# A change to a kernel

A Trainium2 kernel in Tile. Each change is traced through the code before it is run; then its result is given, and at the end why.

## The inputs

From the reference program:

~~~python
D_MODEL = 2048
BATCH = 1
SEQ = 256
DEPTH = 1
D_MIX = D_MODEL
W_ATTN = D_MIX // 4
W_CONV = D_MIX // 4
W_HGRN = D_MIX // 4
W_RET = D_MIX - W_ATTN - W_CONV - W_HGRN
HEAD_DIM = 64
N_ATTN_HEADS = W_ATTN // HEAD_DIM
N_KV_HEADS = 2
WINDOW = 128
ATTN_BLOCK = 128
CONV_WIDTH = 3
HGRN_HEADS = 4
HGRN_DK = W_HGRN // HGRN_HEADS
HGRN_DV = W_HGRN // HGRN_HEADS
HGRN_CHUNK = 64
RET_HEADS = 4
RET_DK = W_RET // RET_HEADS
RET_DV = W_RET // RET_HEADS
RET_CHUNK = 128
N_EXPERTS = 16
N_GROUPS = 4
EXPERTS_PER_GROUP = N_EXPERTS // N_GROUPS
TOP_K = 2
D_EXPERT = 1024
DEEPNORM_ALPHA = (2.0 * DEPTH) ** 0.25
DEEPNORM_BETA = (8.0 * DEPTH) ** -0.25
LN_EPS = 1e-5
HEAD_NORM_EPS = 1e-6
D_IN_PROJ = sum(SPLIT_SIZES)
SPLIT_POINTS = tuple(sum(SPLIT_SIZES[:i + 1]) for i in range(len(SPLIT_SIZES) - 1))
kernel_name = "hybrid_parallel_groups_deepnorm_grouped_moe"
_drawn_inputs = setup_inputs
def setup_inputs(seed: int = 0) -> dict:
    key = jax.random.key(seed)
    ks = jax.random.split(key, 21)
    f32 = jnp.float32
    def nrm(k, shape, scale):
        return jax.random.normal(k, shape, f32) * scale
    gamma0 = 1.0 - 2.0 ** (-5.0 - np.arange(RET_HEADS, dtype=np.float32))
    ret_logit0 = jnp.asarray(np.log(gamma0) - np.log1p(-gamma0), dtype=f32)
    return {
        "x": nrm(ks[0], (BATCH, SEQ, D_MODEL), 1.0),
        "emb_ln_g": 1.0 + nrm(ks[1], (D_MODEL,), 0.02),
        "emb_ln_b": nrm(ks[2], (D_MODEL,), 0.02),
        "w_in": nrm(ks[3], (DEPTH, D_MODEL, D_IN_PROJ), D_MODEL ** -0.5),
        "attn_sink": nrm(ks[4], (DEPTH, N_ATTN_HEADS), 0.5),
        "conv_w": nrm(ks[5], (DEPTH, CONV_WIDTH, W_CONV), CONV_WIDTH ** -0.5),
        "hgrn_lb": nrm(ks[6], (DEPTH, HGRN_HEADS * HGRN_DK), 1.0),
        "hgrn_norm_g": 1.0 + nrm(ks[7], (DEPTH, W_HGRN), 0.02),
        "ret_decay_logit": ret_logit0[None, None, :] + nrm(ks[8], (DEPTH, 2, RET_HEADS), 0.01),
        "ret_norm_g": 1.0 + nrm(ks[9], (DEPTH, W_RET), 0.02),
        "w_out": nrm(ks[10], (DEPTH, D_MIX, D_MODEL), D_MIX ** -0.5 * DEEPNORM_BETA),
        "ln1_g": 1.0 + nrm(ks[11], (DEPTH, D_MODEL), 0.02),
        "ln1_b": nrm(ks[12], (DEPTH, D_MODEL), 0.02),
        "router_w": nrm(ks[13], (D_MODEL, N_EXPERTS), D_MODEL ** -0.5),
        "router_b": nrm(ks[14], (N_EXPERTS,), 0.01),
        "w_gate": nrm(ks[15], (DEPTH, N_EXPERTS, D_MODEL, D_EXPERT), D_MODEL ** -0.5),
        "w_up": nrm(ks[16], (DEPTH, N_EXPERTS, D_MODEL, D_EXPERT), D_MODEL ** -0.5),
        "w_down": nrm(ks[17], (DEPTH, N_EXPERTS, D_EXPERT, D_MODEL), D_EXPERT ** -0.5 * DEEPNORM_BETA),
        "ln2_g": 1.0 + nrm(ks[18], (DEPTH, D_MODEL), 0.02),
        "ln2_b": nrm(ks[19], (DEPTH, D_MODEL), 0.02),
    }
def setup_inputs(seed=0):
    import zlib
    import numpy as np
    out = dict(_drawn_inputs(seed))
    spreads = {}
    factors = {'attn_sink': 92.786,
     'hgrn_norm_g': 23.752,
     'ret_norm_g': 30.106,
     'ln2_g': 22.852,
     'ln2_b': 23.417,
     'router_b': 4.002}
    for name, (base, spread) in spreads.items():
        noise = np.random.default_rng([zlib.crc32(name.encode()), seed]).standard_normal(out[name].shape)
        drawn = base * np.exp(spread * noise) if base else spread * noise
        out[name] = __import__('jax').numpy.asarray(drawn.astype(out[name].dtype))
    for name, factor in factors.items():
        out[name] = (out[name] * factor).astype(out[name].dtype)
    return out
~~~

## The kernel

This version passes the check below. Parts that the changes do not touch are left out, as marked.

~~~python
import math
from contextlib import ExitStack
import concourse.bass as bass
import concourse.tile as tile
from concourse import mybir
from concourse._compat import with_exitstack
from concourse.masks import make_identity
F32 = mybir.dt.float32
F32R = mybir.dt.float32r
BF16 = mybir.dt.bfloat16
I8 = mybir.dt.int8
AF = mybir.ActivationFunctionType
ALU = mybir.AluOpType
AX = mybir.AxisListType
PSUM = bass.MemoryType.PSUM
P = 128
S = 256
D = 2048
KD = D // P
NT = S // P
HEADS = 4
A_HEADS = 8
NE = 16
NG = 4
EG = 4
FE = 1024
CAP = 64
OVF_AT = 4
N_RING_0 = 3
N_RING_A = 11
N_RING_B = 2
N_RING = N_RING_0 + N_RING_A + N_RING_B
WINDOW = 128
LN_EPS = 1e-5
HN_EPS = 1e-6
ALPHA = 2.0 ** 0.25
_SPLIT = dict(a_q=512, a_k=128, a_v=128, c_b=512, c_c=512, c_h=512, g_q=512, g_zf=512, g_zb=512,
              g_i=512, g_o=512, r_q=512, r_k=512, r_v=512, r_g=512)
COL = {}
_o = 0
for _n, _w in _SPLIT.items():
    COL[_n] = _o
    _o += _w
Y_ATTN, Y_CONV, Y_HGRN, Y_RET = 0, 4, 8, 12
WARM = (12, 12, 3, 3, 22)
AHEAD = (3, 6, 9, 11, 14, 16, 19, 21, 24, 27, 29)
GATHER = {0: ((0, 2), (2, 2)), 2: ((4, 4),), 4: ((8, 4),), 6: ((12, 4),)}
def view(ap, offset, dims):
    return bass.AP(tensor=ap.tensor, offset=ap.offset + offset,
                   ap=[list(ap.ap[0])] + [list(d) for d in dims])
@with_exitstack
def encoder_kernel(ctx, tc, x, emb_ln_g, emb_ln_b, w_in, attn_sink, conv_w, hgrn_lb, hgrn_norm_g,
                   ret_decay_logit, ret_norm_g, w_out, ln1_g, ln1_b, router_w, router_b,
                   w_gate, w_up, w_down, ln2_g, ln2_b, out):
    nc = tc.nc
    V, A, G, T = nc.vector, nc.scalar, nc.gpsimd, nc.tensor
    const = ctx.enter_context(tc.tile_pool(name="const", bufs=1, side="left"))
    stat = ctx.enter_context(tc.tile_pool(name="stat", bufs=4, side="left"))
    acc_pool = ctx.enter_context(tc.tile_pool(name="ps_acc", bufs=4, space=PSUM))
    mix_ps = ctx.enter_context(tc.tile_pool(name="ps_mix", bufs=4, space=PSUM))
    def bank(name):
        return mix_ps.tile([P, 512], F32, name=name, tag="mix")
    def abank(name):
        return acc_pool.tile([P, 512], F32, name=name, tag="acc")
    w_cm = tc.tile_pool(name="wstage", bufs=1, side="left")
    wp = w_cm.__enter__()
    y_cm = tc.tile_pool(name="ypool", bufs=1, side="left")
    yp = y_cm.__enter__()
    ring_0 = ctx.enter_context(tc.tile_pool(name="ring_0", bufs=1, side="right",
                                             reuse_waits="tile"))
    m_cm = tc.tile_pool(name="mixing", bufs=1, side="right")
    mp = m_cm.__enter__()
    order = tc.manual_schedule(engines={mybir.EngineType.PE, mybir.EngineType.Pool,
                                        mybir.EngineType.SP})
    order.__enter__()
    rings = [(ring_0, N_RING_0)]
    n_ring = [0]
    spare = []
    fetched = []
    def wtile(name):
        if n_ring[0] == N_RING and spare:
            return spare.pop(0)
        i = n_ring[0] % N_RING
        n_ring[0] += 1
        for pool, n in rings:
            if i < n:
                return pool.tile([P, 2048], F32, name=name, tag="w", bufs=n)
            i -= n
    def load_gate_up(e, k0, wi):
        wt = wtile(f"w{wi}_{e}_{k0}").rearrange("p (k f) -> p k f", k=2)
        nc.sync.dma_start(wt, (w_gate, w_up)[wi][0, e, k0 * P:(k0 + 2) * P, :]
                          .rearrange("(k p) f -> p k f", p=P))
        return wt
    def fetch(n):
        for _ in range(n):
            i = len(fetched)
            fetched.append(load_gate_up(0, i // 2 * 2, i % 2))
    x_sb = const.tile([P, NT, D], F32, name="x_sb")
    for t in range(NT):
        for c in range(2):
            nc.sync.dma_start(x_sb[:, t, c * 1024:(c + 1) * 1024],
                              x[0, t * P:(t + 1) * P, c * 1024:(c + 1) * 1024])
    ident = const.tile([P, P], F32, name="ident")
    make_identity(nc, ident)
    half = const.tile([P, 2 * HEADS], F32, name="half")
    G.memset(half[:], -0.5)
    rows_e = mp.tile([32, P], F32, name="rows_e")
    for i, src in enumerate((emb_ln_g, emb_ln_b)):
        A.dma_start(rows_e[16 * i:16 * i + 16, :], src.rearrange("(k p) -> k p", p=P))
    def wdma(src, k0, c0, n, name):
        raw = wp.tile([P, 2, 512], F32, name=f"raw_{name}", tag="raw", bufs=4)
        nc.sync.dma_start(raw[:, :, :n], src[k0 * P:(k0 + 2) * P, c0:c0 + n]
                          .rearrange("(k p) c -> p k c", p=P))
        return raw
    raws = [wdma(w_in[0], k0, COL["g_zf"], 512, f"g_zf{k0}") for k0 in range(0, 8, 2)]
    NROW = 16 * 4 + 12 + 4 * 3
    rows = const.tile([NROW, P], F32, name="rows")
    R_1G, R_1B, R_2G, R_2B, R_CW, R_HG, R_RG, R_LB = 0, 16, 32, 48, 64, 76, 80, 84
    for r0, n, src in ((R_LB, 4, hgrn_lb[0]), (R_1G, 16, ln1_g[0]), (R_1B, 16, ln1_b[0]),
                       (R_2G, 16, ln2_g[0]), (R_2B, 16, ln2_b[0]), (R_HG, 4, hgrn_norm_g[0]),
                       (R_RG, 4, ret_norm_g[0])):
        nc.sync.dma_start(rows[r0:r0 + n, :], src.rearrange("(k p) -> k p", p=P))
    nc.sync.dma_start(rows[R_CW:R_CW + 12, :], conv_w[0].rearrange("w (k p) -> (w k) p", p=P))
    dl_bc = const.tile([P, 8], F32, name="dl_bc")
    nc.sync.dma_start(dl_bc[:], ret_decay_logit.rearrange("o a h -> o (a h)").broadcast_to([P, 8]))
    sink_bc = const.tile([P, A_HEADS], F32, name="sink_bc")
    nc.sync.dma_start(sink_bc[:], attn_sink.broadcast_to([P, A_HEADS]))
    rb_bc = const.tile([P, NE], F32, name="rb_bc")
    nc.sync.dma_start(rb_bc[:], router_b.rearrange("(o e) -> o e", o=1).broadcast_to([P, NE]))
    rw_sb = const.tile([P, KD, NE], F32, name="rw_sb")
    nc.sync.dma_start(rw_sb[:], router_w.rearrange("(k p) e -> p k e", p=P))
    def blk(name):
        return mp.tile([P, 1024], F32, name=name, tag="blk", bufs=10)
    def rstd_of(dst, var, eps):
        n = var.shape[-1]
        G.tensor_scalar(dst, var, float(eps), None, op0=ALU.add)
        G.tensor_tensor(out=dst, in0=dst, in1=half[:, :n], op=ALU.pow)
    def affine(i, dst, src, scale, shift):
        if i % 2:
            A.activation(dst, src, AF.Identity, bias=shift, scale=scale)
        else:
            V.tensor_scalar(dst, src, scale, shift, op0=ALU.mult, op1=ALU.add)
    masks = const.tile([P, 7, P], I8, name="masks")
    slot = const.tile([P, CAP], F32, name="slot")
    tri = const.tile([P, P], BF16, name="tri")
    ones_bf = const.tile([P, P], BF16, name="ones_bf")
    ones = const.tile([P, P], F32, name="ones")
    lower = const.tile([P, 4, 4], I8, name="lower")
    cols = const.tile([P, NROW], F32, name="cols")
    lbs = const.tile([P, 4, 4], F32, name="lbs")
    lg = const.tile([P, 8], F32, name="lg")
    dabs = mp.tile([P, 384], F32, name="dabs")
    rpos = mp.tile([P, 384], F32, name="rpos")
    rneg = mp.tile([P, 384], F32, name="rneg")
    def col(base, k):
        return cols[:, base + k:base + k + 1]
    zmask = mp.tile([P, P], I8, name="zmask")
    def level_masks(levels):
        for i in levels:
            m = 1 << i
            mk = masks[:, i, :].rearrange("p (n m) -> p n m", m=m)
            G.affine_select(out=mk, in_=zmask.rearrange("p (n m) -> p n m", m=m),
                            pattern=[[-m, P // m], [0, m]], compare_op=ALU.is_ge, fill=1.0,
                            base=0, channel_multiplier=1)
            G.affine_select(out=mk, in_=mk, pattern=[[m, P // m], [0, m]], compare_op=ALU.is_ge,
                            fill=1.0, base=m - 1, channel_multiplier=-1)
    def router_masks():
        G.iota(slot[:], pattern=[[1, CAP]], base=1, channel_multiplier=0,
               allow_small_or_imprecise_dtypes=True)
        G.memset(ones_bf[:], 1.0)
        G.affine_select(out=tri[:], in_=ones_bf[:], pattern=[[1, P]], compare_op=ALU.is_gt, fill=0.0,
                        base=0, channel_multiplier=-1)
        G.memset(ones[:], 1.0)
        G.affine_select(out=lower[:], in_=zmask[:, :16].rearrange("p (a b) -> p a b", a=4),
                        pattern=[[-1, 4], [1, 4]], compare_op=ALU.is_ge,
                        fill=1.0, base=0, channel_multiplier=0)
    def distances():
        rel = mp.tile([P, 384], F32, name="rel", tag="dec", bufs=2)
        G.iota(rel[:], pattern=[[1, 384]], base=-P, channel_multiplier=-1,
               allow_small_or_imprecise_dtypes=True)
        far = mp.tile([P, 384], F32, name="far", tag="dec", bufs=2)
        G.tensor_scalar(rpos[:], rel[:], 0.0, None, op0=ALU.max)
        G.tensor_scalar(rneg[:], rel[:], -1.0, 0.0, op0=ALU.mult, op1=ALU.max)
        G.tensor_add(dabs[:], rpos[:], rneg[:])
        G.tensor_scalar(far[:], dabs[:], float(WINDOW), 1e30, op0=ALU.is_gt, op1=ALU.mult)
        G.tensor_add(dabs[:], dabs[:], far[:])
    def keep_warm(n):
        pw = bank("pw")
        for _ in range(n):
            T.matmul(pw[:, :P], ident[:], ident[:], start=True, stop=True)
    start = tc.manual_schedule(engines={mybir.EngineType.DVE, mybir.EngineType.Activation})
    start.__enter__()
    cols_e = mp.tile([P, 32], F32, name="cols_e")
    hT_hi = mp.tile([P, KD, S], F32R, name="hT_hi")
    hT_lo = mp.tile([P, KD, S], F32R, name="hT_lo")
    st_e = stat.tile([P, NT, 4, 6], F32, name="st_e", bufs=1)
    mv_e = stat.tile([P, NT, 2], F32, name="mv_e", bufs=1)
    rs_e = stat.tile([P, NT], F32, name="rs_e", bufs=1)
    nmr_e = stat.tile([P, 1], F32, name="nmr_e", bufs=1)
    h32 = {}
    def x_part(t, c):
        return x_sb[:, t, c * 512:(c + 1) * 512]
    def x_stats(t, cs):
        for c in cs:
            V.bn_stats(out=st_e[:, t, c, :], in_=x_part(t, c))
    def x_mean(t):
        V.bn_aggr(out=mv_e[:, t, :], in_=st_e[:, t].rearrange("p a b -> p (a b)"))
        rstd_of(rs_e[:, t:t + 1], mv_e[:, t, 1:2], LN_EPS)
    def x_norm(t, c):
        sl = x_part(t, c)
        if t == 0:
            A.activation(sl, sl, AF.Identity, bias=nmr_e[:], scale=rs_e[:, 0:1])
        else:
            V.tensor_scalar(sl, sl, mv_e[:, 1, 0:1], rs_e[:, 1:2], op0=ALU.subtract, op1=ALU.mult)
    def x_turn(t, c):
        pt = bank(f"pt_x{t}_{c}")
        for j in range(4):
            k = c * 4 + j
            T.transpose(pt[:, j * P:(j + 1) * P], x_sb[:, t, k * P:(k + 1) * P], ident[:])
        h32[t, c] = pt, blk(f"h32_{t}_{c}")[:, :512].rearrange("p (j t) -> p j t", j=4)
    def x_affine(t, c, js, i):
        pt, h = h32[t, c]
        for j in js:
            k = c * 4 + j
            affine(i, h[:, j, :], pt[:, j * P:(j + 1) * P], cols_e[:, k:k + 1],
                   cols_e[:, 16 + k:17 + k])
    def x_hi(t, c, j0=0, n=4):
        k0 = c * 4 + j0
        A.copy(hT_hi[:, k0:k0 + n, t * P:(t + 1) * P], h32[t, c][1][:, j0:j0 + n, :])
    def x_lo(t, c, j0=0, n=4):
        k0 = c * 4 + j0
        (V if t else G).tensor_tensor(out=hT_lo[:, k0:k0 + n, t * P:(t + 1) * P],
                                      in0=h32[t, c][1][:, j0:j0 + n, :],
                                      in1=hT_hi[:, k0:k0 + n, t * P:(t + 1) * P].bitcast(F32),
                                      op=ALU.subtract)
    def w_hi(raw, n, name):
        his = [wp.tile([P, 512], F32R, name=f"hi_{name}_{kk}", tag="hi", bufs=4) for kk in range(2)]
        for kk in range(2):
            A.copy(his[kk][:, :n], raw[:, kk, :n])
        return his
    def w_lo(raw, his, n, name, kks=(0, 1)):
        los = []
        for kk in kks:
            lo = wp.tile([P, 512], F32R, name=f"lo_{name}_{kk}", tag="lo", bufs=4)
            V.tensor_sub(lo[:, :n], raw[:, kk, :n], his[kk][:, :n].bitcast(F32))
            los.append(lo)
        return los
    G.memset(zmask[:], 0)
# ... lines 249 to 266 left out
    def first_chunks():
        def w_split(i):
            raw = raws.pop(0) if raws else wdma(w_in[0], 2 * i, COL["g_zf"], 512, f"g_zf{2 * i}")
            hi = w_hi(raw, 512, f"g_zf{2 * i}")
            return hi, w_lo(raw, hi, 512, f"g_zf{2 * i}")
        x_affine(0, 0, range(4), 1)
        x_hi(0, 0)
# ... lines 274 to 279 left out
        keep_warm(WARM[3])
        raw = raws.pop(0)
        hi = w_hi(raw, 512, "g_zf0")
        lo = []
# ... lines 284 to 324 left out
    def constants():
# ... lines 326 to 336 left out
        lt = mp.tile([P, 3, 8], F32, name="lt")
# ... lines 338 to 354 left out
    def pump():
        while tasks:
            try:
                next(tasks[0])
                return
            except StopIteration:
                tasks.pop(0)
    def drain():
        while tasks:
            pump()
    def wload(src, k0, c0, n, name):
        raw = wdma(src, k0, c0, n, name)
        hi = w_hi(raw, n, name)
        return hi, w_lo(raw, hi, n, name)
    def project(name, ft, tf, chunks=None):
        c0 = COL[name]
        n = ft * P + tf
        accs = [abank(f"acc_{name}{i}") for i in range((ft + 1) // 2)]
        acct = [abank(f"act_{name}{t}") for t in range(NT)] if tf else []
        for k0 in range(0, KD, 2):
# ... lines 375 to 393 left out
    y_hi = yp.tile([P, KD, S], F32R, name="y_hi")
    y_lo = yp.tile([P, KD, S], F32R, name="y_lo")
    def split_y(f, src32, n):
        A.copy(y_hi[:, f:f + n, :], src32)
        V.tensor_sub(y_lo[:, f:f + n, :], src32, y_hi[:, f:f + n, :].bitcast(F32))
    def to_y(name, src, f0, gcol):
        y32 = blk(f"y32_{name}").rearrange("p (f s) -> p f s", f=4)
        for fp in range(2):
# ... lines 402 to 415 left out
    def to_tokens(name, acct):
        o = blk(name).rearrange("p (t f) -> p t f", t=NT)
        for t in range(NT):
            A.copy(o[:, t, :], acct[t][:])
        return o
    def silu_gate(name, acct):
        o = blk(f"s_{name}").rearrange("p (t f) -> p t f", t=NT)
        for t in range(NT):
            A.activation(o[:, t, :], acct[t][:], AF.Sigmoid)
            V.tensor_mul(o[:, t, :], o[:, t, :], acct[t][:])
        return o
    QQ = mp.tile([P, 2, HEADS, S], F32, name="QQ", tag="big", bufs=1)
    KK = ring_0.tile([P, 2, HEADS, S], F32, name="KK", tag="w", bufs=N_RING_0)
    TT = []
# ... lines 430 to 453 left out
    def hgrn_levels():
# ... lines 455 to 466 left out
        for lev in range(7):
            m = 1 << lev
            n2 = HEADS * S // (2 * m)
            def part(arr, j, side):
                return view(arr[:, j, 0, :], side * m, [[2 * m, n2], [1, m]])
            def tot(arr, side, n):
                return view(arr[:, 0, :], side * m, [[2 * m, n2], [0, n]])
            km = blk(f"km{m}")
# ... lines 475 to 508 left out
    def hgrn_out(gi, sgo):
        yh = blk("yh").rearrange("p (t f) -> p t f", t=NT)
        for b in range(NT):
# ... lines 512 to 517 left out
            ms = stat.tile([P, HEADS], F32, name=f"ms_h{b}", tag="ms")
            sq = mp.tile([P, 512], F32, name=f"sq_h{b}", tag="tmp", bufs=2)
# ... lines 520 to 542 left out
    def attention(aq, ak, av):
        def scores(g, b):
# ... lines 545 to 559 left out
            mx = stat.tile([P, 4], F32, name=f"mx{b}{g}", tag="mx")
# ... lines 561 to 563 left out
            es = stat.tile([P, 4], F32, name=f"es{b}{g}", tag="es")
# ... lines 565 to 567 left out
            den = stat.tile([P, 4], F32, name=f"den{b}{g}", tag="den")
# ... lines 569 to 576 left out
        def transposed(g, b, sc, pT):
            for hp in range(2):
                pp = bank(f"pp{b}{g}{hp}")
                for hh in range(2):
                    for sb in range(NT):
                        T.transpose(pp[:, (hh * 2 + sb) * P:(hh * 2 + sb + 1) * P],
                                    sc[:, hp * 2 + hh, sb * P:(sb + 1) * P], ident[:])
                V.tensor_copy(pT[hp][:, :, :, b, :], pp.rearrange("p (h s t) -> p h s t", h=2, s=NT))
        def weighted(g, pT):
            po = bank(f"pa{g}")
            for hp in range(2):
                for j in range(2):
                    for sb in range(NT):
                        T.matmul(po[64 * j:64 * j + 64, hp * S:(hp + 1) * S],
                                 av[:, sb, g * 64:(g + 1) * 64],
                                 pT[hp][:, j, sb].rearrange("p b t -> p (b t)"),
                                 start=(sb == 0), stop=(sb == NT - 1))
            split_y(Y_ATTN + 2 * g, po.rearrange("p (f s) -> p f s", f=2), 2)
        held = []
        for g in range(2):
            pT = [blk(f"pT{g}{hp}").rearrange("p (h s b t) -> p h s b t", h=2, s=NT, b=NT)
                  for hp in range(2)]
            for b in range(NT):
# ... lines 600 to 602 left out
                if held:
                    held.pop(0)()
                    yield
                held.append(lambda g=g, b=b, sc=sc, pT=pT: transposed(g, b, sc, pT))
            held.append(lambda g=g, pT=pT: weighted(g, pT))
        yield
        yield
# ... lines 610 to 625 left out
    def value_rows():
        pt = bank("pt_v")
        for t in range(NT):
            T.transpose(pt[:, t * P:(t + 1) * P], vT[:, t * P:(t + 1) * P], ident[:])
        A.copy(akv[:, 512:768], pt[:, :S])
        yield
    tasks.append(value_rows())
    tasks.append(attention(aq, ak, av))
    for c in range(4):
        for par, op in ((emb_ln_g, ALU.mult), (emb_ln_b, ALU.add)):
            bc = mp.tile([P, 512], F32, name=f"bc{c}{op}", tag="tmp", bufs=2)
# ... lines 637 to 641 left out
    def ret_scores(rq, rk, Aret):
        for h in range(HEADS):
            dec = mp.tile([P, 384], F32, name=f"dec{h}", tag="dec", bufs=2)
            V.tensor_scalar(dec[:], rpos[:], lg[:, h:h + 1], None, op0=ALU.mult)
            V.scalar_tensor_tensor(out=dec[:], in0=rneg[:], scalar=lg[:, 4 + h:5 + h], in1=dec[:],
                                   op0=ALU.mult, op1=ALU.add)
            A.activation(dec[:], dec[:], AF.Exp)
            V.tensor_add(dec[:, P:2 * P], dec[:, P:2 * P], ident[:])
            pr = bank(f"pr{h}")
            for b in range(NT):
                T.matmul(pr[:, b * S:(b + 1) * S], rk[:, h, b * P:(b + 1) * P], rq[:, h, :],
                         start=True, stop=True)
            for b in range(NT):
                V.tensor_mul(Aret[:, h, b, :], pr[:, b * S:(b + 1) * S],
                             dec[:, (1 - b) * P:(1 - b) * P + S])
            yield
    def ret_out(Aret, rv, srg):
        yr = blk("yr").rearrange("p (t f) -> p t f", t=NT)
        for b in range(NT):
            po = bank(f"pr_o{b}")
            for h in range(HEADS):
                o = po[:, h * P:(h + 1) * P]
                for sb in range(NT):
                    T.matmul(o, Aret[:, h, sb, b * P:(b + 1) * P], rv[:, sb, h * P:(h + 1) * P],
                             start=(sb == 0), stop=(sb == NT - 1))
            st = stat.tile([P, HEADS, 6], F32, name=f"st_r{b}", tag="st")
            mv = stat.tile([P, HEADS, 2], F32, name=f"mv_r{b}", tag="mvh")
            for h in range(HEADS):
                V.bn_stats(out=st[:, h, :], in_=po[:, h * P:(h + 1) * P])
                V.bn_aggr(out=mv[:, h, :], in_=st[:, h, :])
            rs = stat.tile([P, HEADS], F32, name=f"rs_r{b}", tag="ms")
            rstd_of(rs[:], mv[:, :, 1], HN_EPS)
            for h in range(HEADS):
                sl = yr[:, b, h * P:(h + 1) * P]
                V.tensor_scalar(sl, po[:, h * P:(h + 1) * P], mv[:, h, 0:1], rs[:, h:h + 1],
                                op0=ALU.subtract, op1=ALU.mult)
            G.tensor_mul(yr[:, b, :], yr[:, b, :], srg[:, b, :])
            yield
        yield
        yield
        yield
        yield
        to_y("r", yr, Y_RET, R_RG)
        yield
# ... lines 686 to 692 left out
        A.mul(rk[:, 2 * i:2 * i + 2, :].rearrange("p h s -> p (h s)"), accs[i][:], float(P) ** -0.5)
    Aret = mp.tile([P, HEADS, NT, S], F32, name="Aret", tag="big", bufs=1)
    tasks.append(ret_scores(rq, rk, Aret))
    _, acct = project("r_v", 0, 512)
    rv = to_tokens("rv", acct)
    _, acct = project("r_g", 0, 512)
    srg = silu_gate("r_g", acct)
    tasks.append(ret_out(Aret, rv, srg))
    fetch(1)
    grw = const.tile([P, KD, 2, NE], F32, name="grw")
    rsum = const.tile([P, 2, NE], F32, name="rsum")
    def router_sums():
        for i, base in ((0, R_1G), (1, R_1B)):
            V.tensor_tensor(out=grw[:, :, i, :], in0=rw_sb[:],
                            in1=cols[:, base:base + KD].rearrange("p (k o) -> p k o", o=1)
                            .to_broadcast([P, KD, NE]), op=ALU.mult)
        ksum = stat.tile([P, 2, NE], F32, name="ksum", tag="ksum", bufs=1)
        V.reduce_sum(ksum[:], grw.rearrange("p k i e -> p i e k"), axis=AX.X)
        yield
        pl = bank("prs")
        T.matmul(pl[:, :2 * NE], ones[:], ksum.rearrange("p i e -> p (i e)"), start=True, stop=True)
        V.tensor_copy(rsum[:, 0, :], pl[:, :NE])
        V.tensor_add(rsum[:, 1, :], pl[:, NE:2 * NE], rb_bc[:])
        yield
    tasks.append(router_sums())
    accs, _ = project("c_c", 4, 0)
    cc = blk("cc").rearrange("p (f s) -> p f s", f=4)
# ... lines 720 to 726 left out
    def convolution():
        for f in range(4):
            w = [col(R_CW, 4 * j + f) for j in range(3)]
            V.tensor_scalar(cv[:, f, 0:1], cc[:, f, 0:1], w[1], None, op0=ALU.mult)
            V.tensor_scalar(cv[:, f, 1:S], cc[:, f, 0:S - 1], w[0], None, op0=ALU.mult)
            V.scalar_tensor_tensor(out=cv[:, f, 1:S], in0=cc[:, f, 1:S], scalar=w[1],
                                   in1=cv[:, f, 1:S], op0=ALU.mult, op1=ALU.add)
            V.scalar_tensor_tensor(out=cv[:, f, 0:S - 1], in0=cc[:, f, 1:S], scalar=w[2],
                                   in1=cv[:, f, 0:S - 1], op0=ALU.mult, op1=ALU.add)
            yield
    tasks.append(convolution())
    accs, _ = project("c_b", 4, 0)
    drain()
    for i in range(2):
        sl = cv[:, 2 * i:2 * i + 2, :].rearrange("p f s -> p (f s)")
        V.tensor_mul(sl, sl, accs[i][:])
        split_y(Y_CONV + 2 * i, cv[:, 2 * i:2 * i + 2, :], 2)
    m_cm.__exit__(None, None, None)
    ring_a = ctx.enter_context(tc.tile_pool(name="ring_a", bufs=1, side="right",
                                             reuse_waits="tile"))
    rings.append((ring_a, N_RING_A))
    pre_cm = tc.tile_pool(name="pre", bufs=1, side="right")
    pre = pre_cm.__enter__()
    st1 = const.tile([P, NT, 4, 6], F32, name="st1")
    rlog = const.tile([P, NT, NE], F32, name="rlog")
    strips = const.tile([P, NE], F32, name="strips")
    V.reduce_sum(strips[:], ident.rearrange("p (j e) -> p e j", j=4)[:, :NE, :], axis=AX.X)
    logT = []
    def router_part(n):
        preT = pre.tile([P, NT, 512], F32, name=f"preT{n}", tag="preT")
# ... lines 757 to 763 left out
        if n == 0:
            logT.append(bank("plogT"))
        for j in range(4):
            T.matmul(logT[0][32 * j:32 * j + 32, :S],
                     grw[:, 4 * n + j].rearrange("p i e -> p (i e)"),
                     preT[:, :, j * P:(j + 1) * P], start=(n == 0), stop=(n == 3))
        yield
    warm = const.tile([P, 1], F32, name="warm")
    A.activation(warm[:], y_hi[:, Y_CONV, 0:1].bitcast(F32), AF.Exp, scale=0.0)
    korder = [8, 10, 12, 14, 0, 2, 4, 6]
    for n in range(4):
        acct = [abank(f"wo{n}_{t}") for t in range(NT)]
        for k0 in korder:
            hi, lo = wload(w_out[0], k0, n * 512, 512, f"o{n}_{k0}")
            step = n * 8 + korder.index(k0)
            if step in AHEAD:
                fetch(1)
            for t in range(NT):
# ... lines 782 to 793 left out
        for t in range(NT):
            V.bn_stats(out=st1[:, t, n, :], in_=x_sb[:, t, n * 512:(n + 1) * 512])
        tasks.append(router_part(n))
    drain()
    logS = pre.tile([P, NT, 512], F32, name="logS", tag="preT")[:, 0, :S]
    V.tensor_copy(logS, logT[0][:, :S])
    pl = bank("plog")
    for t in range(NT):
        T.matmul(pl[:, t * NE:(t + 1) * NE], logS[:, t * P:(t + 1) * P], strips[:], start=True,
                 stop=True)
    keep_warm(WARM[4])
    pre_cm.__exit__(None, None, None)
    y_cm.__exit__(None, None, None)
    w_cm.__exit__(None, None, None)
    ring_b = ctx.enter_context(tc.tile_pool(name="ring_b", bufs=1, side="left", reuse_waits="tile"))
    rings.append((ring_b, N_RING_B))
    mo = ctx.enter_context(tc.tile_pool(name="moe", bufs=2, side="left", reuse_waits="tile"))
    mv1 = const.tile([P, NT, 2], F32, name="mv1")
    for t in range(NT):
        V.bn_aggr(out=mv1[:, t, :], in_=st1[:, t].rearrange("p a b -> p (a b)"))
    rs1 = const.tile([P, NT], F32, name="rs1")
    rstd_of(rs1[:], mv1[:, :, 1], LN_EPS)
    nmr1 = const.tile([P, NT], F32, name="nmr1")
    V.scalar_tensor_tensor(out=nmr1[:], in0=mv1[:, :, 0], scalar=-1.0, in1=rs1[:], op0=ALU.mult,
                           op1=ALU.mult)
    def bc_last(ap2, n):
        return ap2.rearrange("p (a o) -> p a o", o=1).to_broadcast([P, ap2.shape[-1], n])
    rt = const.tile([P, 4, NT], F32, name="rt")
# ... lines 822 to 827 left out
    def rows_norm(c):
        for t in range(NT):
            sl = x_sb[:, t, c * 512:(c + 1) * 512]
            A.activation(sl, sl, AF.Identity, bias=nmr1[:, t:t + 1], scale=rs1[:, t:t + 1])
# ... lines 832 to 839 left out
    prob = const.tile([P, NT, NE], F32, name="prob")
    V.tensor_tensor(out=prob[:], in0=rlog[:], in1=bc_last(rt[:, 1, :], NE), op=ALU.mult)
    cmp2 = mo.tile([P, 512], F32, name="cmp2", tag="hh")
    cmp_a, cmp_b = [cmp2[:, 128 * i:128 * i + 128].rearrange("p (n a b) -> p n a b", a=4, b=4)
                    for i in range(2)]
    def ranks(dst, vals, n):
        other = view(vals, 0, [[4, n], [0, 4], [1, 4]])
        mine = view(vals, 0, [[4, n], [1, 4], [0, 4]])
        V.tensor_tensor(out=cmp_a[:, :n], in0=other, in1=mine, op=ALU.is_gt)
        V.tensor_tensor(out=cmp_b[:, :n], in0=other, in1=mine, op=ALU.is_ge)
        V.copy_predicated(cmp_a[:, :n], view(lower[:], 0, [[0, n], [4, 4], [1, 4]]), cmp_b[:, :n])
        V.reduce_sum(dst, cmp_a[:, :n], axis=AX.X)
    probg = prob.rearrange("p t (g e) -> p (t g) e", g=NG)
    rank = const.tile([P, 8, 4], F32, name="rank")
    ranks(rank[:], prob[:, 0, :], 8)
    comb = const.tile([P, 8, 4], F32, name="comb")
    V.scalar_tensor_tensor(out=comb[:], in0=rank[:], scalar=1.5, in1=probg, op0=ALU.is_lt,
                           op1=ALU.mult)
    V.tensor_scalar(rank[:], rank[:], 1.5, None, op0=ALU.is_lt)
    gsc = const.tile([P, 8], F32, name="gsc")
    V.reduce_sum(gsc[:], comb[:], axis=AX.X)
    grank = const.tile([P, 2, 4], F32, name="grank")
    ranks(grank[:], gsc[:], 2)
    sel = const.tile([P, 8, 4], BF16, name="sel")
# ... lines 864 to 870 left out
    T.matmul(pp[:, 2 * NE:3 * NE], ones_bf[:], sel_te[:, 0, :], start=True, stop=False)
    T.matmul(pp[:, 2 * NE:3 * NE], ones_bf[:], sel_te[:, 1, :], start=False, stop=True)
    V.scalar_tensor_tensor(out=rank[:], in0=gr8, scalar=0.5, in1=rank[:], op0=ALU.is_lt,
                           op1=ALU.mult)
    sel32 = rank.rearrange("p (t g) e -> p t (g e)", t=NT)
    posm = const.tile([P, NT, NE], F32, name="posm")
    V.scalar_tensor_tensor(out=posm[:], in0=pp[:, :2 * NE].rearrange("p (t e) -> p t e", t=NT),
                           scalar=1.0, in1=sel32, op0=ALU.add, op1=ALU.mult)
    def gather(pr):
        hot = mo.tile([P, NT, 2, CAP], F32, name=f"hot{pr}", tag="hot", bufs=3)
        V.tensor_tensor(out=hot[:], in0=view(slot[:], 0, [[0, NT], [0, 2], [1, CAP]]),
                        in1=view(posm[:, 0, :], 2 * pr, [[NE, NT], [1, 2], [0, CAP]]),
                        op=ALU.is_equal)
        xg = mo.tile([P, KD, P], F32, name=f"xg{pr}", tag="xg")
        def rows_of(k0, n=4):
            pt = bank(f"pg{pr}_{k0}")
            for j in range(n):
                k = k0 + j
                for t in range(NT):
                    T.matmul(pt[:, j * P:(j + 1) * P], x_sb[:, t, k * P:(k + 1) * P],
                             hot[:, t].rearrange("p e s -> p (e s)"), start=(t == 0),
                             stop=(t == NT - 1))
            for j in range(n):
                k = k0 + j
                affine(j, xg[:, k, :], pt[:, j * P:(j + 1) * P], col(R_1G, k), col(R_1B, k))
        return hot, xg, rows_of
    def gate_up(e, xg, before=None):
        ei = e % 2
        pgu = [abank(f"p{n}{e}") for n in ("g", "u")]
        for k0 in range(0, KD, 2):
            if before is not None:
                before(k0)
            for wi in range(2):
                i = k0 + wi
                wt = fetched[i] if e == 0 and i < len(fetched) else load_gate_up(e, k0, wi)
                for kk in range(2):
                    k = k0 + kk
                    for hf in range(2):
                        T.matmul(pgu[wi][64 * hf:64 * hf + 64, :], xg[:, k, ei * CAP:(ei + 1) * CAP],
                                 wt[:, kk, hf * 512:(hf + 1) * 512], start=(k == 0),
                                 stop=(k == KD - 1))
        return pgu
    hot, xg, rows_of = gather(0)
    accum = mo.tile([P, NT, D], F32, name="accum_w", tag="accum", bufs=1)
    spare += [mo.tile([P, D], F32, name="yy_w", tag="yy", bufs=1)[:],
              mo.tile([P, D], F32, name="xg_w", tag="xg")[:], accum[:, 0, :], accum[:, 1, :]]
    pgu = gate_up(0, xg, lambda k0: [rows_of(*kn) for kn in GATHER.get(k0, ())])
    order.__exit__(None, None, None)
    comb_te = comb.rearrange("p (t g) e -> p t (g e)", t=NT)
    V.reduce_max(rt[:, 2, :], gsc.rearrange("p (t g) -> p t g", t=NT), axis=AX.X)
# ... lines 921 to 923 left out
    cmax = const.tile([P, 1], F32, name="cmax")
    V.reduce_max(cmax[:], pp[:, 2 * NE:3 * NE], axis=AX.X)
    cmax_i = const.tile([P, 1], mybir.dt.int32, name="cmax_i")
    V.tensor_copy(cmax_i[:], cmax[:])
    crest = const.tile([P, NT, NE], F32, name="crest")
    V.scalar_tensor_tensor(out=crest[:], in0=posm[:], scalar=CAP + 0.5, in1=comb_te, op0=ALU.is_gt,
                           op1=ALU.mult)
    def bcast_row(name, base, c):
        pb = bank(name)
        for j in range(4):
            r = base + c * 4 + j
            T.matmul(pb[:, j * P:(j + 1) * P], ident[:NROW, r:r + 1].to_broadcast([NROW, P]),
                     rows[:], start=True, stop=True)
        return pb
    def start_accum():
        for c in range(4):
            sl = slice(c * 512, (c + 1) * 512)
            pb = bcast_row(f"b1g{c}", R_1G, c)
            for t in range(NT):
                V.scalar_tensor_tensor(out=accum[:, t, sl], in0=x_sb[:, t, sl], scalar=ALPHA,
                                       in1=pb[:], op0=ALU.mult, op1=ALU.mult)
            pb = bcast_row(f"b1b{c}", R_1B, c)
            for t in range(NT):
                V.scalar_tensor_tensor(out=accum[:, t, sl], in0=pb[:], scalar=ALPHA,
                                       in1=accum[:, t, sl], op0=ALU.mult, op1=ALU.add)
    eid = const.tile([P, NE], F32, name="eid")
    G.iota(eid[:], pattern=[[1, NE]], base=0, channel_multiplier=0,
           allow_small_or_imprecise_dtypes=True)
    def overflow(t, ht):
# ... lines 953 to 960 left out
        cur = const.tile([P, 1], F32, name=f"ocur{t}")
        V.memset(cur[:], 0.0)
        with tc.For_i(0, NE, 1) as e:
            oh = mo.tile([P, NE], F32, name=f"ooh{t}", tag="ct")
            ce = mo.tile([P, 1], F32, name=f"oce{t}", tag="ct")
            V.scalar_tensor_tensor(out=oh[:], in0=eid[:], scalar=cur[:, 0:1], in1=crest[:, t, :],
                                   op0=ALU.is_equal, op1=ALU.mult)
            V.reduce_sum(ce[:], oh[:], axis=AX.X)
            V.tensor_scalar(cur[:], cur[:], 1.0, None, op0=ALU.add)
            hid = mo.tile([P, 8, P], F32, name=f"ohid{t}", tag="yy", bufs=1)
            def ow(src, name):
                wt = mo.tile([P, 512], F32, name=name, tag="hh")
                nc.sync.dma_start(wt.rearrange("p (o f) -> p o f", o=1),
                                  src.rearrange("o p f -> p o f"))
                return wt
            for fh in range(2):
                pgu = [abank(f"op{n}{t}{fh}") for n in ("g", "u")]
                for k in range(KD):
                    for wi, w in ((0, w_gate), (1, w_up)):
                        wt = ow(w[0, bass.ds(e, 1), k * P:(k + 1) * P, fh * 512:(fh + 1) * 512],
                                f"ow{t}{wi}_{fh}_{k}")
                        for f in range(4):
                            T.matmul(pgu[wi][:, f * P:(f + 1) * P], wt[:, f * P:(f + 1) * P],
                                     ht[:, k, :], start=(k == 0 and f == 0), stop=(k == KD - 1),
                                     skip_group_check=True)
                hv = hid[:, fh * 4:fh * 4 + 4, :].rearrange("p f s -> p (f s)")
                A.activation(hv, pgu[0][:], AF.Sigmoid)
                V.tensor_mul(hv, hv, pgu[0][:])
                V.tensor_mul(hv, hv, pgu[1][:])
            for c in range(4):
                po = bank(f"opo{t}{c}")
# ... lines 992 to 997 left out
                                       op1=ALU.add)
    def hidden(e, pgu, tag="hT"):
        hh = mo.tile([P, 512], F32, name=f"hh{e}", tag="hh")
        A.activation(hh[:], pgu[0][:], AF.Sigmoid)
        V.tensor_mul(hh[:], hh[:], pgu[0][:])
        V.tensor_mul(hh[:], hh[:], pgu[1][:])
        pt = bank(f"pht{e}")
        for j in range(4):
            T.transpose(pt[:, j * P:(j + 1) * P], hh[:, j * P:(j + 1) * P], ident[:])
        hT = mo.tile([P, 4, P], F32, name=f"hT{e}", tag=tag, bufs=1)
        A.copy(hT.rearrange("p j s -> p (j s)"), pt[:])
        return hT
    def down(e, hT, yy):
        p0 = 64 * (e % 2)
        pd = [abank(f"pd{b}{e}") for b in range(2)]
        for fc in range(8):
            wt = wtile(f"wd_{e}_{fc}")
            nc.sync.dma_start(wt[:], w_down[0, e, fc * P:(fc + 1) * P, :])
            hf, j = fc // 4, fc % 4
            for b in range(2):
                for dh in range(2):
                    T.matmul(pd[b][64 * dh:64 * dh + 64, :], hT[:, j, 64 * hf:64 * hf + 64],
                             wt[:, (2 * b + dh) * 512:(2 * b + dh + 1) * 512], start=(fc == 0),
                             stop=(fc == 7))
        for b in range(2):
            for dh in range(2):
                dst = yy[p0:p0 + 64, (2 * b + dh) * 512:(2 * b + dh + 1) * 512]
                (A.copy if dh else V.tensor_copy)(dst, pd[b][64 * dh:64 * dh + 64, :])
    def weights_of(pr, hot):
        hc = mo.tile([P, NT, 2, CAP], F32, name=f"hc{pr}", tag="hot", bufs=3)
        for i in range(2):
            V.tensor_tensor(out=hc[:, :, i, :], in0=hot[:, :, i, :],
                            in1=view(comb[:, 0, :], 2 * pr + i, [[NE, NT], [0, CAP]]), op=ALU.mult)
        pt = bank(f"pct{pr}")
        for t in range(NT):
            T.transpose(pt[:, t * P:(t + 1) * P], hc[:, t].rearrange("p e s -> p (e s)"), ident[:])
        ct = mo.tile([P, S], F32, name=f"ct{pr}", tag="ct")
        V.tensor_copy(ct[:], pt[:, :S])
        return ct
    def scatter(name, ct, yy):
        for c in range(4):
            for t in range(NT):
                ps = bank(f"psc{name}_{t}{c}")
                T.matmul(ps[:], ct[:, t * P:(t + 1) * P], yy[:, c * 512:(c + 1) * 512], start=True,
                         stop=True)
                sl = accum[:, t, c * 512:(c + 1) * 512]
                V.tensor_add(sl, sl, ps[:])
    NP = NE // 2
    pending = None
    for pr in range(NP):
        if pr == OVF_AT:
            scatter(*pending)
            pending = None
            n_max = nc.values_load(cmax_i[0:1, 0:1])
            with tc.If(n_max > CAP):
                ht = mo.tile([P, KD, P], F32, name="ohT", tag="xg")
                for t in range(NT):
                    overflow(t, ht)
        lastp = pr == NP - 1
        if pr > 0:
            pgu = gate_up(2 * pr, xg)
        ct = weights_of(pr, hot)
        hT = hidden(2 * pr, pgu)
        if pending is not None:
            scatter(*pending)
        if not lastp:
            yy = mo.tile([P, D], F32, name=f"yy{pr}", tag="yy", bufs=1)
            down(2 * pr, hT, yy)
        if pr == 0:
            accum = mo.tile([P, NT, D], F32, name="accum", tag="accum", bufs=1)
            start_accum()
        if lastp:
            g2b2 = []
            def before(k0):
                if k0 in (8, 12):
                    gb = wtile(f"ln2_{k0}")
                    for i in range(4):
                        pb = bcast_row(f"b2{k0}{i}", R_2G if k0 == 8 else R_2B, i)
                        A.copy(gb[:, i * 512:(i + 1) * 512], pb[:])
                    g2b2.append(gb)
            pgu = gate_up(2 * pr + 1, xg, before)
        else:
            pgu = gate_up(2 * pr + 1, xg)
            hot_n, xg_n, rows_of = gather(pr + 1)
            for k0 in range(0, KD, 4):
                rows_of(k0)
        hT2 = hidden(2 * pr + 1, pgu, "yy" if lastp else "hT")
        if not lastp:
            down(2 * pr + 1, hT2, yy)
            pending = (f"{pr}", ct, yy)
            hot, xg = hot_n, xg_n
    st2 = const.tile([P, NT, 8, 6], F32, name="st2")
    hTs = (hT, hT2)
    blocks = [(0, 512), (512, 512), (1024, 512), (1536, 256), (1792, 256)]
    def pieces_of(b):
        if b < 4:
            return [[(ei, q * 4, 4) for ei in range(2)] for q in range(2)]
        return [[(0, 0, 4)], [(0, 4, 4)], [(1, 0, 4)], [(1, 4, 4)]]
    loads = {}
    for b, (c0, w) in enumerate(blocks):
        for pieces in pieces_of(b):
            for ei, k0, n in pieces:
                wt = wtile(f"wl{b}_{ei}{k0}")[:, :n * w].rearrange("p (k f) -> p k f", k=n)
                nc.sync.dma_start(wt, w_down[0, NE - 2 + ei, k0 * P:(k0 + n) * P, c0:c0 + w]
                                  .rearrange("(k p) f -> p k f", p=P))
                loads[b, ei, k0] = wt
    def last_scatter(b, pd):
        c0, w = blocks[b]
        yl = mo.tile([P, 512], F32, name=f"yl{b}", tag="hh")[:, :w]
        A.copy(yl, pd[:, :w])
        ps = bank(f"psl{b}0")
        for t in range(NT):
            if w == 512 and t:
                ps = bank(f"psl{b}1")
            o = 0 if w == 512 else t * w
            T.matmul(ps[:, o:o + w], ct[:, t * P:(t + 1) * P], yl, start=True, stop=True)
            if w == 512:
                sl = accum[:, t, c0:c0 + w]
                V.tensor_add(sl, sl, ps[:])
        if w < 512:
            sl = accum[:, :, c0:c0 + w]
            V.tensor_add(sl, sl, ps.rearrange("p (t f) -> p t f", t=NT))
        for t in range(NT):
            for i in range(c0 // S, (c0 + w) // S):
                V.bn_stats(out=st2[:, t, i, :], in_=accum[:, t, i * S:(i + 1) * S])
    pds = []
    with tc.manual_schedule(engines={mybir.EngineType.PE}):
        for b, (c0, w) in enumerate(blocks):
            pds.append(abank(f"pdl{b}"))
            for i, pieces in enumerate(pieces_of(b)):
                for j in range(pieces[0][2]):
# ... lines 1129 to 1136 left out
    mv2 = const.tile([P, NT, 2], F32, name="mv2")
# ... lines 1138 to 1142 left out
    rs2 = const.tile([P, NT], F32, name="rs2")
    rstd_of(rs2[:], mv2[:, :, 1], LN_EPS)
    nmr2 = const.tile([P, NT], F32, name="nmr2")
    parts = {i: (accum[:, i // 4, i % 4 * 512:(i % 4 + 1) * 512], slice(i % 4 * 512, (i % 4 + 1) * 512),
                 i // 4) for i in range(2 * 4)}
    def center_gain(i):
        sl, cs, t = parts[i]
        V.scalar_tensor_tensor(out=sl, in0=sl, scalar=mv2[:, t, 0:1], in1=g2b2[0][:, cs],
                               op0=ALU.subtract, op1=ALU.mult)
    def scale_shift(i):
        sl, cs, t = parts[i]
        V.scalar_tensor_tensor(out=sl, in0=sl, scalar=rs2[:, t:t + 1], in1=g2b2[1][:, cs],
                               op0=ALU.mult, op1=ALU.add)
    def norm(i):
        sl, cs, t = parts[i]
        A.activation(sl, sl, AF.Identity, bias=nmr2[:, t:t + 1], scale=rs2[:, t:t + 1])
    def gain(i, eng):
        sl, cs, t = parts[i]
        eng.tensor_mul(sl, sl, g2b2[0][:, cs])
    def shift(i, eng):
        sl, cs, t = parts[i]
        eng.tensor_add(sl, sl, g2b2[1][:, cs])
    def store(i):
        sl, cs, t = parts[i]
        nc.sync.dma_start(out[0, t * P:(t + 1) * P, cs], sl)
    center_gain(0)
    center_gain(1)
# ... lines 1170 to 1194 left out
    store(7)
    finish.__exit__(None, None, None)
_INS = ['x', 'emb_ln_g', 'emb_ln_b', 'w_in', 'attn_sink', 'conv_w', 'hgrn_lb', 'hgrn_norm_g',
        'ret_decay_logit', 'ret_norm_g', 'w_out', 'ln1_g', 'ln1_b', 'router_w', 'router_b',
        'w_gate', 'w_up', 'w_down', 'ln2_g', 'ln2_b']
def kernel(**inputs):
# ... lines 1201 to 1205 left out
    for name in _INS:
        a = np.ascontiguousarray(inputs[name])
        arrays[f"in_{name}"] = a
        args.append(nc.dram_tensor(f"in_{name}", a.shape, mybir.dt.from_np(a.dtype),
                                   kind="ExternalInput").ap())
    args.append(nc.dram_tensor("out_0", (1, S, D), F32, kind="ExternalOutput").ap())
# ... lines 1212 to 1216 left out
~~~

## The check

Each version is built for the chip and then run in the instruction-level simulator with its race detector on. The run must end, and the outputs must be finite and agree with the reference within bounds. A version can fail by a data race, a semaphore race, a deadlock, NaN or inf, wrong values, a read of memory that it has not written, or a refusal by the build. The simulator fills memory that was never written with NaN and refuses most reads of bytes that still belong to an earlier tile. Tile gives a tile its slot at its first write; tiles of one tag take their slots in the order in which the code first writes them, while other ready work may be reordered; a deadlock over slots is found when the kernel is built.

## Change 1, to the kernel above

~~~diff
--- before.py
+++ after.py
@@ -29,7 +29,8 @@
 N_RING_0 = 3
 N_RING_A = 11
 N_RING_B = 2
-N_RING = N_RING_0 + N_RING_A + N_RING_B
+N_RING_C = 1
+N_RING = N_RING_0 + N_RING_A + N_RING_B + N_RING_C
 WINDOW = 128
 LN_EPS = 1e-5
 HN_EPS = 1e-6
@@ -43,7 +44,7 @@
     _o += _w
 Y_ATTN, Y_CONV, Y_HGRN, Y_RET = 0, 4, 8, 12
 WARM = (12, 12, 3, 3, 22)
-AHEAD = (3, 6, 9, 11, 14, 16, 19, 21, 24, 27, 29)
+AHEAD = (3, 6, 9, 11, 14, 16, 19, 21, 24, 27, 28, 30, 31)
 GATHER = {0: ((0, 2), (2, 2)), 2: ((4, 4),), 4: ((8, 4),), 6: ((12, 4),)}
 def view(ap, offset, dims):
     return bass.AP(tensor=ap.tensor, offset=ap.offset + offset,
@@ -62,6 +63,7 @@
         return mix_ps.tile([P, 512], F32, name=name, tag="mix")
     def abank(name):
         return acc_pool.tile([P, 512], F32, name=name, tag="acc")
+    ring_b = ctx.enter_context(tc.tile_pool(name="ring_b", bufs=1, side="left", reuse_waits="tile"))
     w_cm = tc.tile_pool(name="wstage", bufs=1, side="left")
     wp = w_cm.__enter__()
     y_cm = tc.tile_pool(name="ypool", bufs=1, side="left")
@@ -107,11 +109,15 @@
     rows_e = mp.tile([32, P], F32, name="rows_e")
     for i, src in enumerate((emb_ln_g, emb_ln_b)):
         A.dma_start(rows_e[16 * i:16 * i + 16, :], src.rearrange("(k p) -> k p", p=P))
+    w_raw = [None]
     def wdma(src, k0, c0, n, name):
-        raw = wp.tile([P, 2, 512], F32, name=f"raw_{name}", tag="raw", bufs=4)
-        nc.sync.dma_start(raw[:, :, :n], src[k0 * P:(k0 + 2) * P, c0:c0 + n]
-                          .rearrange("(k p) c -> p k c", p=P))
-        return raw
+        if k0 % 4 == 0:
+            raw = ring_b.tile([P, 4, 512], F32, name=f"raw_{name}", tag="w", bufs=N_RING_B)
+            for h in range(0, 4, 2):
+                nc.sync.dma_start(raw[:, h:h + 2, :n], src[(k0 + h) * P:(k0 + h + 2) * P, c0:c0 + n]
+                                  .rearrange("(k p) c -> p k c", p=P))
+            w_raw[0] = raw
+        return w_raw[0][:, k0 % 4:k0 % 4 + 2, :]
     raws = [wdma(w_in[0], k0, COL["g_zf"], 512, f"g_zf{k0}") for k0 in range(0, 8, 2)]
     NROW = 16 * 4 + 12 + 4 * 3
     rows = const.tile([NROW, P], F32, name="rows")
@@ -127,7 +133,7 @@
     nc.sync.dma_start(sink_bc[:], attn_sink.broadcast_to([P, A_HEADS]))
     rb_bc = const.tile([P, NE], F32, name="rb_bc")
     nc.sync.dma_start(rb_bc[:], router_b.rearrange("(o e) -> o e", o=1).broadcast_to([P, NE]))
-    rw_sb = const.tile([P, KD, NE], F32, name="rw_sb")
+    rw_sb = wp.tile([P, KD, NE], F32, name="rw_sb")
     nc.sync.dma_start(rw_sb[:], router_w.rearrange("(k p) e -> p k e", p=P))
     def blk(name):
         return mp.tile([P, 1024], F32, name=name, tag="blk", bufs=10)
@@ -140,11 +146,11 @@
             A.activation(dst, src, AF.Identity, bias=shift, scale=scale)
         else:
             V.tensor_scalar(dst, src, scale, shift, op0=ALU.mult, op1=ALU.add)
-    masks = const.tile([P, 7, P], I8, name="masks")
+    masks = wp.tile([P, 7, P], I8, name="masks")
     slot = const.tile([P, CAP], F32, name="slot")
     tri = const.tile([P, P], BF16, name="tri")
     ones_bf = const.tile([P, P], BF16, name="ones_bf")
-    ones = const.tile([P, P], F32, name="ones")
+    ones = wp.tile([P, P], F32, name="ones")
     lower = const.tile([P, 4, 4], I8, name="lower")
     cols = const.tile([P, NROW], F32, name="cols")
     lbs = const.tile([P, 4, 4], F32, name="lbs")
@@ -699,7 +705,7 @@
     srg = silu_gate("r_g", acct)
     tasks.append(ret_out(Aret, rv, srg))
     fetch(1)
-    grw = const.tile([P, KD, 2, NE], F32, name="grw")
+    grw = wp.tile([P, KD, 2, NE], F32, name="grw")
     rsum = const.tile([P, 2, NE], F32, name="rsum")
     def router_sums():
         for i, base in ((0, R_1G), (1, R_1B)):
@@ -744,7 +750,7 @@
     m_cm.__exit__(None, None, None)
     ring_a = ctx.enter_context(tc.tile_pool(name="ring_a", bufs=1, side="right",
                                              reuse_waits="tile"))
-    rings.append((ring_a, N_RING_A))
+    rings += [(ring_a, N_RING_A), (ring_b, N_RING_B)]
     pre_cm = tc.tile_pool(name="pre", bufs=1, side="right")
     pre = pre_cm.__enter__()
     st1 = const.tile([P, NT, 4, 6], F32, name="st1")
@@ -805,8 +811,8 @@
     pre_cm.__exit__(None, None, None)
     y_cm.__exit__(None, None, None)
     w_cm.__exit__(None, None, None)
-    ring_b = ctx.enter_context(tc.tile_pool(name="ring_b", bufs=1, side="left", reuse_waits="tile"))
-    rings.append((ring_b, N_RING_B))
+    ring_c = ctx.enter_context(tc.tile_pool(name="ring_c", bufs=1, side="left", reuse_waits="tile"))
+    rings.append((ring_c, N_RING_C))
     mo = ctx.enter_context(tc.tile_pool(name="moe", bufs=2, side="left", reuse_waits="tile"))
     mv1 = const.tile([P, NT, 2], F32, name="mv1")
     for t in range(NT):
@@ -877,7 +883,7 @@
     V.scalar_tensor_tensor(out=posm[:], in0=pp[:, :2 * NE].rearrange("p (t e) -> p t e", t=NT),
                            scalar=1.0, in1=sel32, op0=ALU.add, op1=ALU.mult)
     def gather(pr):
-        hot = mo.tile([P, NT, 2, CAP], F32, name=f"hot{pr}", tag="hot", bufs=3)
+        hot = mo.tile([P, NT, 2, CAP], F32, name=f"hot{pr}", tag="hot", bufs=2)
         V.tensor_tensor(out=hot[:], in0=view(slot[:], 0, [[0, NT], [0, 2], [1, CAP]]),
                         in1=view(posm[:, 0, :], 2 * pr, [[NE, NT], [1, 2], [0, CAP]]),
                         op=ALU.is_equal)
@@ -1024,7 +1030,7 @@
                 dst = yy[p0:p0 + 64, (2 * b + dh) * 512:(2 * b + dh + 1) * 512]
                 (A.copy if dh else V.tensor_copy)(dst, pd[b][64 * dh:64 * dh + 64, :])
     def weights_of(pr, hot):
-        hc = mo.tile([P, NT, 2, CAP], F32, name=f"hc{pr}", tag="hot", bufs=3)
+        hc = mo.tile([P, NT, 2, CAP], F32, name=f"hc{pr}", tag="hot", bufs=2)
         for i in range(2):
             V.tensor_tensor(out=hc[:, :, i, :], in0=hot[:, :, i, :],
                             in1=view(comb[:, 0, :], 2 * pr + i, [[NE, NT], [0, CAP]]), op=ALU.mult)
~~~

### Trace

1. The hunks, in order.
- `N_RING_C = 1`; `N_RING` goes from 16 to 17, the modulus in `wtile`.
- `AHEAD` goes from 11 to 13 entries; 29 becomes 28, 30, 31.
- `ring_b` opens at the start, below `wstage`.
- `wdma` takes a [P,4,512] tile of `ring_b`, tag "w", 2 slots, when `k0 % 4 == 0`, and returns a half of it.
- `rw_sb`, `masks`, `ones`, `grw` move from `const` to `wp`.
- `ring_b` joins `rings` together with `ring_a`.
- `ring_c`, one slot of 8 KiB, opens where `ring_b` did.
- `hot` and `hc`, tag "hot", go from 3 slots to 2.

2. `wdma` halves. Does an odd-pair call return stale rows? Call `k0=0` loads row blocks 0..3 and returns `[:, 0:2]`; `k0=2` returns `[:, 2:4]` of the same tile. `raws` makes two tiles (0, 4) in two slots. `korder = [8, 10, 12, 14, 0, 2, 4, 6]` pairs 8/10, 12/14, 0/2, 4/6, each with the multiple of 4 first. `project` steps `range(0, KD, 2)`; its body is left out. The tile is 4·512·4 = 8192 B, equal to a `wtile` tile. Both DMAs go out on `nc.sync` without a cast, and both halves are written before `w_hi` reads either.

3. Fetches during `w_out`. `wtile` maps `i = n % 17`: 0–2 `ring_0`, 3–13 `ring_a`, 14–15 `ring_b`, 16 `ring_c`. The printed fetches are 1 + 13 = 14; left-out lines may hold more. The passing version had no pool for i ≥ 14 at this stage, so at most 14 − 11 = 3 came earlier and the new total is at most 16. In that case steps 30 and 31 land in `ring_b`. Step 30: `wload` writes raw `o3_4` into one slot, then `fetch(1)` needs the slot of `o3_0`, last read by `w_hi`/`w_lo` at step 29. Step 31: the fetch follows the `wload` that is the last reader of `o3_4`. No later raw needs `ring_b`, and i = 16 is not asked for before `ring_c` exists. No cycle here.

4. Tiles moved to `wp`. Is any read after `w_cm.__exit__`? `rw_sb` and `ones` are read in `router_sums`; `grw` in `router_sums` and `router_part`, both finished by a `drain()` ahead of the exit. `masks` has no printed reader after the mixing phase; `hgrn_levels` is partly left out. `ranks` reads `lower` and the router count reads `ones_bf`, both still in `const`. Writers are unchanged.

5. Tag "hot" with 2 slots. `hot0` takes A, `hc0` takes B. `hot1` needs A: the readers of `hot0` are `rows_of` and `weights_of(0)`, both earlier in the code. `hc1` needs B: `hc0` is read only by the transposes in `weights_of(0)`. Trip 3: `hot4` follows `weights_of(3)`, which last reads `hot3`. Trip 7: `hc7` beside `hot7`, no further gather. Two slots suffice.

6. Spare tiles. `if n_ring[0] == N_RING and spare` now fires at 17. Expert 0's gate and up tiles are n = 0..15 however many were fetched ahead. `wd_0_0` is n = 16, in `ring_c`. `wd_0_1`..`wd_0_4` pop `yy_w`, `xg_w` and the halves of `accum_w`, with `n_ring` fixed at 17. `yy0` is first written after the `fc == 7` matmuls, `xg1` and `accum` later still, so each spare is released in time.

7. The long-lived ring tiles. `gb = wtile(f"ln2_{k0}")` is read only by the tail, `g2b2[0][:, cs]` in `center_gain` and `gain`, `g2b2[1][:, cs]` in `scale_shift` and `shift`. Which pool holds it? Counted calls before `ln2_8`:
- `gate_up` of experts 0..14: 15·16 = 240.
- `down` of experts 0..13 (`if not lastp`): 14·8 = 112, less 4 spares = 108.
- expert 15, `k0` = 0, 2, 4, 6: 8; `before(8)` runs ahead of the loads of `k0 = 8`.

Total 356. The printed part of `overflow` loads through `ow` from `mo` and adds nothing. In the passing version 356 % 16 = 4 and 361 % 16 = 9, both in `ring_a` with 11 slots, so nine slots stayed free to cycle. Now 356 = 20·17 + 16: `ln2_8` goes to `ring_c`, `bufs=1`. `ln2_12` is n = 361, i = 4, `ring_a`.

8. The next tile of `ring_c` is n = 373. Is it reached? 357–360 are `k0` = 8, 10; 361 is `ln2_12`; 362–365 are `k0` = 12, 14. The `loads` loop makes 4·4 + 4 = 20 tiles, 366..385. Block 0 takes 366–369; block 1 takes 370 `wl1_00`, 371 `wl1_10`, 372 `wl1_04`, 373 `wl1_14`. So the DMA into `wl1_14` needs the only slot of `ring_c`, held by `ln2_8`, whose first write (`A.copy(gb[...], pb[:])`) comes earlier in the code.

9. The chain. `ln2_8` is released after `center_gain`, which reads `mv2` and `accum`. Its slices of `accum` include columns 512:1024, which `last_scatter(1, ...)` adds to from `pdl1`; `st2` takes its `bn_stats` from the same columns. `pdl1` is the product with the block 1 weights, `wl1_14` among them; those matmul lines and the writer of `mv2` are left out, but `loads` has no other purpose in the printed code. So `wl1_14` waits for `center_gain(1)`, which waits for `last_scatter(1)`, which waits for `wl1_14`. No reordering frees a second slot. This is a slot cycle on every schedule.

10. Space. In the early phases `ring_b` (16384 B) replaces tag "raw" (4·4096 B), and the moved tiles stay live, so the total holds. Expert phase, bytes per partition:
- rings 17·8192 = 139264.
- `mo`: hh 4096, hot 2048, xg 16384, accum 16384, yy 8192, ct 2048, hT 2048 = 51200.
- `x_sb` 16384, other printed `const` tiles 4260.
- printed `stat` tiles 1116.

Sum 212224. The Trainium skill, "SBUF — State Buffer", gives about 208 KiB usable, about 212,800 B. That leaves about 600 B before padding and left-out tiles. Growth over the passing version is 8192 − (1024 + 896 + 512 + 2048 + 1024) = 2688 B. The printed tiles fit; a refusal for space stays possible and cannot be settled from them.

11. Weighing. The `wdma` halves, the moved tiles, the two "hot" slots and the spares all close. Space is tight but unproven as a fault. The cycle of steps 7–9 follows from a count of printed calls and holds unless a left-out line calls `wtile` and shifts n. It ranks first. The forecast is a deadlock over the single `ring_c` slot between `ln2_8` and `wl1_14`, found at build, with a space refusal as the second possibility.

Verdict before the run: it deadlocks (chance of passing: 6 in 100).

### Result

The version deadlocked.

~~~text
DeadlockException: Deadlock detected!
Tile wl1_14_9668 (needed by I-9669, InstDMACopy from kernel.py::1107) is waiting for a slot of tag 'w' of pool 'ring_c' (bufs=1); all of that tag's slots are held by ln2_8_9544.
If the tiles on a line above must be live at the same time, raise bufs= for their tag or give some of them another tag.
  line 1218, in kernel: with tile.TileContext(nc) as tc:
~~~

## Trying a fix

Steps 7 to 9 found this: `wl1_14_9668`, loaded by I-9669, is call 373, and `ln2_8_9544`, call 356, holds the one `ring_c` slot. Both have index 16 modulo 17. Asking for the gain row at `k0 = 4` makes it call 352, index 12, in `ring_a`.

~~~diff
--- before.py
+++ after.py
@@ -1076,8 +1076,8 @@
             g2b2 = []
             def before(k0):
-                if k0 in (8, 12):
+                if k0 in (4, 12):
                     gb = wtile(f"ln2_{k0}")
                     for i in range(4):
-                        pb = bcast_row(f"b2{k0}{i}", R_2G if k0 == 8 else R_2B, i)
+                        pb = bcast_row(f"b2{k0}{i}", R_2G if k0 == 4 else R_2B, i)
                         A.copy(gb[:, i * 512:(i + 1) * 512], pb[:])
                     g2b2.append(gb)
~~~

Call 356 becomes an ordinary gate-up tile, freed by its matmuls, so `wl1_14` can take `ring_c`. `ln2_4` at index 12 and `ln2_12` at index 4 hold two of the eleven `ring_a` slots, leaving nine to cycle as before the change. The list order of gain and shift stays. The remaining risks are a fault that the deadlock hid, such as a race seen only in the run, and an unprinted `wtile` call. Chance of passing: 88 in 100.

The patched version passed the check.

The run confirms that the slot cycle is gone and no other fault of the check shows; the patched version was not run on a chip. The patch cures the fault for the check and keeps every line of the change. It gives up one `ring_a` slot from call 352 on. Asking at `k0` 12 and 14, calls 360 and 363, would also put both tiles in `ring_a`.

## Why change 1 failed

A tile waits for a free slot of its tag. If the holder of every slot of the tag is read for the last time only after the waiting tile's data have been used, no slot comes free. Before the change the modulus of 16 dealt both long-lived tiles to the pool with eleven slots, where the others kept turning; the new modulus ended that.

On a chip. The build stops while the instructions are being ordered, so no program exists and nothing reaches a chip.

The trace in hindsight. Steps 7 to 9 decided it, and their counts hold. Step 9 rested on left-out matmul lines and the left-out writer of `mv2`, and steps 3 and 4 rested on left-out lines too. The message confirms the count modulo 17: left-out `wtile` calls, if there are any, moved n only by a multiple of 17.

The space doubt of step 10 is settled: the patched version keeps `ring_c` and every pool size. It also keeps the `wdma` halves, the moved tiles and two "hot" slots, and its pass agrees with steps 2 to 6.

To carry over. When the modulus or pool list of a round-robin tile allocator changes, recount which pool each long-lived tile lands in. Then check that each later tile of that pool that is needed before the holder's last read can get another slot of the tag; where `bufs=1` there is none.
